# A change to a kernel

A Trainium2 kernel in raw Bass. Each change is traced through the code before it is run; then its result is given, and at the end why.

## The inputs

From the reference program:

~~~python
D_MODEL = 1024
BATCH = 1
SEQ = 256
DEPTH = 1
GRID_W = 64
CTX_LEN = 256
N_MIXERS = 2
N_HEADS = 16
HEAD_DIM = D_MODEL // N_HEADS
NA_MAX_ROWS = 8
NA_COLS = 16
POOL_SIZES = (2, 4, 8, 16)
N_POOL_GROUPS = len(POOL_SIZES)
POOL_GROUP_DIM = D_MODEL // N_POOL_GROUPS
N_EXPERTS = 32
TOP_K = 4
D_EXPERT = D_MODEL
SWIGLU_LIMIT = 7.0
SWIGLU_ALPHA = 1.702
RMS_EPS = 1e-6
N_ATTN_LAYERS = (DEPTH + N_MIXERS - 1) // N_MIXERS
N_POOL_LAYERS = DEPTH // N_MIXERS
kernel_name = 'hybrid_natten_pool_moe_dit'
_drawn_inputs = setup_inputs
def setup_inputs(seed: int = 0) -> dict:
    key = jax.random.key(seed)
    ks = jax.random.split(key, 20)
    f32 = jnp.float32
    D = D_MODEL
    nrm = lambda k, shape, s: jax.random.normal(k, shape, f32) * s
    return {
        'x': nrm(ks[0], (BATCH, SEQ, D), 1.0),
        'c': nrm(ks[1], (BATCH, D), 1.0),
        'ctx': nrm(ks[2], (BATCH, CTX_LEN, D), 1.0),
        'c_ctx': nrm(ks[3], (D,), 1.0),
        'ada_w': nrm(ks[4], (DEPTH, D, 6 * D), 0.5 * D ** -0.5),
        'ada_b': nrm(ks[5], (DEPTH, 6 * D), 0.02),
        'norm_g': 1.0 + nrm(ks[6], (DEPTH, 4, D), 0.05),
        'na_w_qkv': nrm(ks[7], (N_ATTN_LAYERS, D, 3 * D), D ** -0.5),
        'na_w_o': nrm(ks[8], (N_ATTN_LAYERS, D, D), D ** -0.5),
        'na_rpb': nrm(ks[9], (N_ATTN_LAYERS, N_HEADS, 2 * NA_MAX_ROWS - 1, 2 * NA_COLS - 1), 0.1),
        'pool_w': nrm(ks[10], (N_POOL_LAYERS, N_POOL_GROUPS, POOL_GROUP_DIM, POOL_GROUP_DIM), POOL_GROUP_DIM ** -0.5),
        'pool_b': nrm(ks[11], (N_POOL_LAYERS, N_POOL_GROUPS, POOL_GROUP_DIM), 0.02),
        'pool_scale': 1.0 + nrm(ks[12], (N_POOL_LAYERS, D), 0.1),
        'moe_w_router': nrm(ks[13], (DEPTH, D, N_EXPERTS), D ** -0.5),
        'moe_b_router': nrm(ks[14], (DEPTH, N_EXPERTS), 0.01),
        'moe_w_up': nrm(ks[15], (DEPTH, N_EXPERTS, D, 2 * D_EXPERT), D ** -0.5),
        'moe_b_up': nrm(ks[16], (DEPTH, N_EXPERTS, 2 * D_EXPERT), 0.02),
        'moe_w_down': nrm(ks[17], (DEPTH, N_EXPERTS, D_EXPERT, D), D_EXPERT ** -0.5),
        'moe_b_down': nrm(ks[18], (DEPTH, N_EXPERTS, D), 0.02),
    }
def setup_inputs(seed=0):
    import zlib
    import numpy as np
    out = dict(_drawn_inputs(seed))
    spreads = {}
    factors = {'na_rpb': 4.332, 'moe_b_up': 8.0, 'moe_b_down': 8.0, 'moe_b_router': 2.778}
    for name, (base, spread) in spreads.items():
        noise = np.random.default_rng([zlib.crc32(name.encode()), seed]).standard_normal(out[name].shape)
        drawn = base * np.exp(spread * noise) if base else spread * noise
        out[name] = __import__('jax').numpy.asarray(drawn.astype(out[name].dtype))
    for name, factor in factors.items():
        out[name] = (out[name] * factor).astype(out[name].dtype)
    return out
~~~

## The kernel

This version passes the check below. Parts that the changes do not touch are left out, as marked.

~~~python
from contextlib import ExitStack
import concourse.bass as bass
import numpy as np
from concourse import mybir
from concourse.alu_op_type import AluOpType as ALU
F32 = mybir.dt.float32
F32R = mybir.dt.float32r
BF16 = mybir.dt.bfloat16
I32 = mybir.dt.int32
ACT = mybir.ActivationFunctionType
AX = mybir.AxisListType
P = 128
D = 1024
TOK = 256
CTX = 256
KC = D // P
HEADS, HD = 16, 64
GRID_W, ROWS, WIN = 64, 4, 16
RPB_ROWS, RPB_COLS = 15, 31
E, TOPK = 32, 4
SLOTS = 64
MAX_EXTRA = (TOK * TOPK) // SLOTS - 1
NCOL = E + MAX_EXTRA + 1
EPS = 1e-6
NEG = -1.0e30
NOT_A_LOGIT = -3.0e38
LIMIT, ALPHA = 7.0, 1.702
HALF = 512
RING = 12
# ... lines 30 to 35 stand in the diff
        def sb(name, shape, dt=F32):
            return st.enter_context(nc.sbuf_tensor(name, shape, dt))
        def also(name, shape):
            with nc.sbuf_tensor(name, shape, F32R) as tensor:
                return tensor
        def sem(name):
            return st.enter_context(nc.semaphore(name))
        pair = [st.enter_context(nc.psum_tensor(f"pair{i}", [P, 2, HALF], F32)) for i in range(4)]
# ... lines 44 to 51 stand in the diff
        hT_mem = sb("hT_mem", [P, KC * 512])
# ... lines 53 to 62 stand in the diff
        v_round = also("v_round", [P, 4 * D])
        v_mem = sb("v_mem", [P, 4 * D])
        v = v_mem[:, :].rearrange("p (t d) -> p t d", t=4)
        xT = v_mem[:, 0:512].rearrange("p (j s) -> p j s", j=4)
        glu = v_mem[:, 512:1024]
        lin = v_mem[:, 1024:1536]
        sig = v_mem[:, 1536:2048]
        act = v_mem[:, 2048:2560]
        aT = v_mem[:, 2560:3072].rearrange("p (j s) -> p j s", j=4)
        y_high, y_low = v_round[:, 3072:3584], hT_low_mem[:, 512:1024]
        combT = v_round[:, 3584:3840].rearrange("p (t s) -> p t s", t=2)
        comb_gates = v_mem[:, 3840:4096]
        wr2 = v_mem[:, 3072:3328].rearrange("p (k e) -> p k e", k=KC)
        wr_shift = v_mem[:, 3328:3584].rearrange("p (k e) -> p k e", k=KC)
        part_logit = v_mem[:, 3584:3840].rearrange("p (t s) -> p t s", t=2)
        logit0, wr_sum, ident4 = v_mem[:, 3872:3904], v_mem[:, 3904:3936], v_mem[:, 3968:4000]
        scale2_col, shift2_col = v_mem[:, 3936:3944], v_mem[:, 3944:3952]
        tmp = v_mem[:, 0:2048].rearrange("p (t d) -> p t d", t=2)
        junk = v_mem[:, 2048:3072]
        mod_high, mod = [], []
        for i in range(4):
            mod_high.append(also(f"mod_high{i}", [P, D]))
            mod.append(sb(f"mod{i}", [P, D]))
        gate1, shift2, scale2, gate2 = mod
        h_high = [m[:, :].rearrange("p (k t) -> p k t", k=2) for m in mod_high]
        probs_mem = mod[2], mod[3]
# ... lines 89 to 95 stand in the diff
        wtmp = pT_mem[:, 0:2 * GRID_W].rearrange("p (i c) -> p i c", i=2)
        grow = pT_mem[0:2 * KC, 640:768]
        crow, csig = pT_mem[0:2 * KC, 768:896], pT_mem[0:2 * KC, 896:1024]
        small = pT_mem[:, 0:12 * E].rearrange("p (i e) -> p i e", e=E)
        pick = pT_mem[:, 384:512].rearrange("p (t s) -> p t s", t=2)
        gT = pT_mem[0:E, 768:768 + TOK]
        comb = pT_mem[:, 512:768].rearrange("p (t a s) -> p t a s", t=2, a=2)
        w_high = [pT_high[:, :], gain_high[:, :]]
        ident = sb("ident", [P, P])
        ones = sb("ones", [P, P])
        before = sb("before", [P, P])
# ... lines 107 to 110 left out
        wmask = sb("wmask", [P, GRID_W])
# ... lines 112 to 116 left out
        ssq = sb("ssq", [P, 4])
        ssq2 = sb("ssq2", [P, 2, 2])
        ssq3 = sb("ssq3", [P, 2])
        ssq4 = sb("ssq4", [P, 2])
        ms = sb("ms", [P, 8, 2])
        rstd = sb("rstd", [P, 8, 2])
        nmax = sb("nmax", [P, 2, 2])
        psum_p = sb("psum_p", [P, 2, 2])
# ... lines 125 to 135 stand in the diff
        owner3 = mod[1][0:3 * E, 576:576 + NCOL]
        bsel = mod[1][0:3 * E, 640:640 + SLOTS // 2].bitcast(BF16)
        gate_slot = sb("gate_slot", [P, 1])
        rank_col = sb("rank_col", [P, 2, NCOL])
        gate_col = sb("gate_col", [P, 2, NCOL])
        block_no = sb("block_no", [E, NCOL])
        whose_i = sb("whose_i", [1, NCOL], I32)
# ... lines 143 to 148 stand in the diff
        in_g0, gcol_ready, cols_ready = sem("in_g0"), sem("gcol_ready"), sem("cols_ready")
        rowsT_done, mod_dve, mod_act = sem("rowsT_done"), sem("mod_dve"), sem("mod_act")
        in_c, in_adab, in_x, in_ctx = sem("in_c"), sem("in_adab"), sem("in_x"), sem("in_ctx")
        in_router, in_gain, in_res = sem("in_router"), sem("in_gain"), sem("in_res")
        in_bdown, in_bup, out_done = sem("in_bdown"), sem("in_bup"), sem("out_done")
        in_bias = [sem(f"in_bias{i}") for i in range(BIAS_SLOTS)]
        pool_step = sem("pool_step")
        consts = sem("consts")
        dve_step = sem("dve_step")
        adab_zero = sem("adab_zero")
        c_sig, c_silu, c_T, cond_ready = sem("c_sig"), sem("c_silu"), sem("c_T"), sem("cond_ready")
        rows_ready, bc_done = sem("rows_ready"), sem("bc_done")
        bc_dve, bc_act = sem("bc_dve"), sem("bc_act")
        ssq_ready, ms_ready, rstd_ready = sem("ssq_ready"), sem("ms_ready"), sem("rstd_ready")
# ... lines 163 to 167 left out
        o_done, o_ready = sem("o_done"), sem("o_ready")
        wo_done, x1_ready, h2_ready = sem("wo_done"), sem("x1_ready"), sem("h2_ready")
        in_rows, colsT_done, wr_ready, logit0_done, logit0_ready = sem("in_rows"), sem("colsT_done"), sem("wr_ready"), sem("logit0_done"), sem("logit0_ready")
        x1T_done, x1T_ready, logit_done = sem("x1T_done"), sem("x1T_ready"), sem("logit_done")
        part_logit_done, part_logit_ready = sem("part_logit_done"), sem("part_logit_ready")
        mx_used = sem("mx_used")
# ... lines 174 to 178 left out
        tables_ready, rank_ready, bsel_ready, bup_split = sem("tables_ready"), sem("rank_ready"), sem("bsel_ready"), sem("bup_split")
# ... lines 180 to 184 left out
        aT_low, aT_high, aT_dve, aT_act = sem("aT_low"), sem("aT_high"), sem("aT_dve"), sem("aT_act")
        y_ready, y_split, slot_gates = sem("y_ready"), sem("y_split"), sem("slot_gates")
        part_done, acc_done = sem("part_done"), sem("acc_done")
        gated, fin_ready = sem("gated"), sem("fin_ready")
        def chunk_here(eng, n):
            eng.wait_ge(slot_in[n % RING], 16 * (n // RING + 1))
        def expert_chunk_here(eng, e, j):
            eng.wait_ge(expert_in[j], e * 16 + 16)
# ... lines 193 to 198 stand in the diff
            else:
                eng.wait_ge(proj_done, i + 1 - i // 8)
        def step_columns(s):
            what, k = s // KC, s % KC
            if what < 2:
                return (QK + k) % RING, slice(D * what, D * what + D)
            return (VV + k // 2) % RING, slice(D * (k % 2), D * (k % 2) + D)
        def token_rows(src):
            return src[0].rearrange("(t p) d -> p t d", p=P)
        def by_row(t):
            return t.rearrange("p (r c) -> p r c", c=GRID_W)
        def backwards(t):
            return by_row(t)[:, :, ::-1]
        def wchunk(n):
            return ring[:, n % RING, :]
        def wpair(n, i):
            return ring[:, (n + i // 2) % RING, D * (i % 2):D * (i % 2) + D]
        def load_bias(eng, h):
            s = h % BIAS_SLOTS
            for half in range(2):
                first = (h * RPB_ROWS + 5 - half) * RPB_COLS + 15 - (GRID_W - 1)
# ... lines 220 to 228 stand in the diff
        DUOS = HEADS
        MASK_AT = [5 + i for i in range(HEADS - BIAS_SLOTS)]
        BC_AT = [1, 3, 5, 7]
        ADA2_AT = 10
        block = st.enter_context(nc.Block())
        @block.sync
        def _(sp):
            ada_k = ada_w[0].rearrange("(k p) n -> k p n", p=P)
# ... lines 237 to 251 left out
            def load(n):
                if n >= RING:
                    sp.wait_ge(ring_free, n - RING + 1)
# ... lines 255 to 258 left out
                sp.dma_start(dst, src).then_inc(slot_in[n % RING], 16)
            sp.dma_start(tokens[:, 0:2, :], token_rows(x)).then_inc(in_x, 16)
            for n in range(4):
                load(n)
            sp.dma_start(tokens[:, 2:4, :], token_rows(ctx_in)).then_inc(in_ctx, 16)
            for n in range(4, ADA1):
                load(n)
            sp.wait_ge(tr_done, 8)
            for h in range(BIAS_SLOTS):
                load_bias(sp, h)
            for n in range(ADA1, WO):
                load(n)
            for h in range(BIAS_SLOTS, HEADS):
                sp.wait_ge(bias_used, 2 * ((h - BIAS_SLOTS) // 2 + 1))
                load_bias(sp, h)
            for n in range(WO, EXP):
                load(n)
            up_2k = w_up[0].rearrange("e (j p k) n -> e j p (k n)", p=P, k=2)
            down_4k = w_down[0].rearrange("e (j p k) n -> e j p (k n)", p=P, k=4)
# ... lines 278 to 294 stand in the diff
                    sp.wait_ge(fin_ready, 2 * t + (i + 1))
                    sp.dma_start(out[0][P * t:P * t + P, h], tmp[:, t, h]).then_inc(out_done, 16)
            sp.wait_ge(out_done, 64)
        @block.gpsimd
        def _(pool):
            g = nc.gpsimd
            n = 0
            g.memset(ones[:, :], 1.0).then_inc(pool_step, 1)
# ... lines 303 to 329 left out
            for j in range(2):
                pool.wait_ge(pool_step, 2 + j)
                g.iota(qcol[64 * j:64 * j + 64, :], [[0, 1]], base=GRID_W - 1, channel_multiplier=-1,
                       allow_small_or_imprecise_dtypes=True).then_inc(pool_step, 1)
            pool.wait_ge(pool_step, 4)
            g.iota(wmask[:, :], [[1, GRID_W]], base=0, channel_multiplier=0,
# ... lines 336 to 339 left out
            g.tensor_scalar(qcol[:, :], qcol[:, :], float(GRID_W - WIN), 0.0, ALU.min, ALU.add).then_inc(pool_step, 1)
# ... lines 341 to 343 left out
            g.tensor_scalar(wtmp[:, 0, :], wmask[:, :], 0.0, NEG, ALU.is_lt, ALU.mult).then_inc(pool_step, 1)
            g.tensor_scalar(wtmp[:, 1, :], wmask[:, :], float(WIN - 1), NEG, ALU.is_gt, ALU.mult).then_inc(pool_step, 1)
# ... lines 346 to 352 left out
            def gain_row(i):
                if i == 1:
                    pool.wait_ge(split_used, 24)
                else:
                    pool.wait_ge(bc_dve, 2 * i - 2)
                pool.dma_start(gain[:, :], norm_g[0][i:i + 1, :].to_broadcast([P, D])).then_inc(in_gain, 16)
            def mask_bias(h):
                s = h % BIAS_SLOTS
                pool.wait_ge(in_bias[s], 32 * (h // BIAS_SLOTS + 1))
                rows8 = bias[:, s, :].rearrange("p (i c) -> p i c", c=GRID_W)
                g.tensor_tensor(rows8, rows8, wmask[:, :].unsqueeze(1).to_broadcast([P, BIAS_ROWS, GRID_W]),
                                ALU.add).then_inc(bias_ready, 1)
            for h in range(BIAS_SLOTS):
                mask_bias(h)
            gain_row(1)
            for m in range(DUOS):
                pool.wait_ge(sum_inv, m + 1)
                for j in range(2):
                    pr = probs[2 * (m % 2) + j]
                    g.tensor_scalar(pr, pr, rinv[:, m % 2, j:j + 1], 1.0, ALU.mult, ALU.mult).then_inc(prob_ready, 1)
                if m in MASK_AT:
                    mask_bias(BIAS_SLOTS + MASK_AT.index(m))
# ... lines 375 to 382 left out
        def _(sc):
# ... lines 384 to 389 left out
            for r in range(2):
                sc.dma_start(adab[r:r + 97:32, :, :], ada_b[0].rearrange("(g j n) -> j g n", g=3, j=4)).then_inc(in_adab, 16)
# ... lines 392 to 398 left out
            for t in range(4):
                sc.wait_ge(in_x if t < 2 else in_ctx, 16)
                s.activation(kT_mem[:, D * t:D * t + D], tokens[:, t, :], ACT.Square,
# ... lines 402 to 409 left out
            for part in range(2):
                for k in range(1, KC, 2):
                    h = hT[:, k, TOK * part:TOK * part + TOK]
                    s.activation(h, h, ACT.Identity, bias=hcol[:, k % 4, k // 4, part:part + 1],
                                 scale=scol[:, k % 4, k // 4, part:part + 1]).then_inc(mod_act, 1)
            for i in range(0, 24, 2):
# ... lines 416 to 418 left out
                elif i < 16:
                    s.activation(kT[:, i - 8, :], bank[i % 8][:, :], ACT.Copy).then_inc(proj_act, 1)
                else:
                    s.activation(v[:, (i - 16) // 2, 0:HALF], bank[i % 8][:, :], ACT.Copy).then_inc(proj_act, 1)
            def take_shift2(i):
                sc.wait_ge(bc_done, 2 + i + 1)
                s.activation(shift2[:, HALF * i:HALF * i + HALF], bank[7][:, :], ACT.Copy).then_inc(bc_act, 1)
            def softmax_exp(m):
# ... lines 427 to 429 left out
                for j in range(2):
                    s.activation(probs[2 * (m % 2) + j], pair[m % 2][:, j, :], ACT.Exp, bias=nmax[:, m % 2, j:j + 1],
                                 accum_out=psum_p[:, m % 2, j:j + 1]).then_inc(exp_ready, 1)
            def take_probsT(m):
                sc.wait_ge(pT_done, m + 1)
                if m >= 2:
                    sc.wait_ge(o_done, m - 1)
# ... lines 437 to 439 left out
            def turn_rows(g, first_row):
                sc.wait_ge(rows_ready, g + 1)
                for j in range(2):
                    row = first_row + 32 * j
                    k = KC * (g - 1) + 4 * j
                    sc.dma_start(ada_rows[k:k + 4, :], adab[row:row + 1, g, :].rearrange("a (m p) -> a m p", p=P)).then_inc(in_rows, 16)
            for m in range(DUOS):
# ... lines 447 to 455 left out
            take_probsT(DUOS - 1)
            def take_exp_gate(t):
                sc.wait_ge(exp_gate_in, t + 1)
                s.activation(small[:, 8 + t, :], small[:, t, :], ACT.Exp, bias=nmax[:, 0, t:t + 1]).then_inc(exp_gate, 1)
            def take_x1T(t, half):
                i = 2 * t + half
                sc.wait_ge(x1T_done, i + 1)
                s.activation(x1T[:, 4 * half:4 * half + 4, P * t:P * t + P], bank[i][:, :].rearrange("p (k t) -> p k t", k=4),
                             ACT.Copy).then_inc(x1T_ready, 1)
# ... lines 465 to 475 stand in the diff
                for i in range(2):
                    if (t, i) != (1, 1):
                        sc.wait_ge(wo_done, 2 * t + i + 1)
                    else:
                        sc.wait_ge(ring_free, EXP)
# ... lines 481 to 486 stand in the diff
                sc.wait_ge(x1_ready, t + 1)
                sc.wait_ge(ssq_ready, 6 + 3 * t)
                s.activation(junk, x1[:, t, :], ACT.Square, accum_out=ssq3[:, t:t + 1]).then_inc(ssq_ready, 1)
            for half in range(2):
                take_x1T(1, half)
            take_part_logit(1)
            take_exp_gate(0)
# ... lines 494 to 506 left out
            def block_step(b, is_first=False):
                sc.wait_ge(combT_done, b + 1)
                if not is_first:
                    sc.wait_ge(combT_ready, b)
                    sc.wait_ge(y_split, b)
                s.activation(comb_gates, bank[4][:, 0:TOK], ACT.Copy, accum_out=gate_slot[:, :]).then_inc(slot_gates, 1)
                sc.wait_ge(glu_ready, b + 1)
                s.activation(sig, glu, ACT.Sigmoid, scale=ALPHA).then_inc(sig_ready, 1)
                take_xe(b + 1)
                sc.wait_ge(aT_high, b + 1)
                s.activation(aT[:, 2:4, :], bank[4][:, 0:TOK].rearrange("p (j s) -> p j s", j=2),
                             ACT.Copy).then_inc(aT_act, 1)
                take_xT(b + 1)
                sc.wait_ge(ring_free, b * PER + (EXP + PER))
                sc.wait_ge(slot_gates, b + 1)
                if not is_first:
# ... lines 523 to 529 stand in the diff
                sc.wait_ge(acc_done, last_block * 4 + (2 * t + 2))
                sc.wait_ge(ssq_ready, 10 + t)
                s.activation(junk, acc[:, t, :], ACT.Square,
                             accum_out=ssq4[:, t:t + 1]).then_inc(ssq_ready, 1)
        @block.vector
        def _(ve):
            d = nc.vector
            steps = [0]
# ... lines 538 to 541 left out
            d.memset(adab[:, :, :], 0.0).then_inc(adab_zero, 1)
            d.memset(condT[:, :, :], 0.0).then_inc(cond_ready, 1)
            ve.wait_ge(c_sig, 1)
            d.tensor_tensor(csig, csig, crow, ALU.mult).then_inc(c_silu, 1)
# ... lines 546 to 549 left out
            def mean_squares(k, src, cols):
                d.tensor_scalar(ms[:, k, 0:cols], src, 1.0 / D, EPS, ALU.mult, ALU.add).then_inc(ms_ready, 1)
            for part in range(2):
# ... lines 553 to 555 left out
                for t in range(2 * part, 2 * part + 2):
                    d.tensor_scalar(tokens[:, t, :], tokens[:, t, :], rstd[:, part, t % 2:t % 2 + 1], None,
                                    ALU.mult).then_inc(mod_ready, 1)
            def take_rows(g):
# ... lines 560 to 562 left out
                else:
                    ve.wait_ge(rowsT_done if g == 1 else bc_done, (1, 4)[g - 1])
                b = (0, 7, 7)[g]
                rows = adab[:, g, :]
# ... lines 567 to 572 left out
            for part in range(2):
                d.scalar_tensor_tensor(scol[:, :, :, part], cols[:, :, 2:4, part], 1.0, gains, ALU.add, ALU.mult).then_inc(cols_ready, 1)
# ... lines 575 to 577 left out
            def modulate_even(part, chunks=range(0, KC, 2)):
                for k in chunks:
                    h = hT[:, k, TOK * part:TOK * part + TOK]
                    d.tensor_scalar(h, h, scol[:, k % 4, k // 4, part:part + 1], hcol[:, k % 4, k // 4, part:part + 1],
                                    ALU.mult, ALU.add).then_inc(mod_dve, 1)
# ... lines 583 to 603 left out
            def take_projections(what):
                for i in range(8 * what + 1, 8 * what + 8, 2):
                    proj_here(ve, i)
                    if what == 0:
                        d.tensor_scalar(by_row(qT[:, i, :]), backwards(bank[i % 8][:, 0:TOK]), HD ** -0.5, None, ALU.mult).then_inc(proj_dve, 1)
                    elif what == 1:
                        d.tensor_copy(kT[:, i - 8, :], bank[i % 8][:, :]).then_inc(proj_dve, 1)
                    else:
                        d.tensor_copy(v[:, (i - 16) // 2, HALF:D], bank[i % 8][:, :]).then_inc(proj_dve, 1)
# ... lines 613 to 633 left out
            def make_gate1(i):
                ve.wait_ge(in_gain, 16)
                ve.wait_ge(bc_done, i + 1)
                h = slice(HALF * i, HALF * i + HALF)
                d.tensor_tensor(gate1[:, h], bank[7][:, :], gain[:, h], ALU.mult).then_inc(bc_dve, 1)
            def scores(m):
# ... lines 640 to 643 left out
                sl, b0 = pair[m % 2][:, :, 0:256], 2 * p % BIAS_SLOTS
                d.tensor_tensor(sl, sl, bias[:, b0:b0 + 2, 2 * GRID_W * (1 - t):2 * GRID_W * (1 - t) + 256], ALU.add).then_inc(bias_used, 1)
# ... lines 646 to 654 left out
            def take_o(p):
                ve.wait_ge(o_done, 2 * p + 2)
                d.tensor_copy(by_row(oT[:, p, :]), backwards(bank[6][:, 0:TOK])).then_inc(o_ready, 1)
            for m in range(DUOS):
# ... lines 659 to 669 left out
            invert(DUOS - 1)
            take_o(HEADS // 2 - 2)
            take_o(HEADS // 2 - 1)
            def scale_router():
                ve.wait_ge(in_router, 32)
                ve.wait_ge(colsT_done, 1)
                d.tensor_copy(shift2_col, bank[7][:, 0:KC])
                step(d.scalar_tensor_tensor(scale2_col, bank[7][:, KC:2 * KC], 1.0, gcol[:, KC:2 * KC], ALU.add, ALU.mult))
                d.tensor_tensor(wr2, wr[:, :, :], scale2_col.unsqueeze(2).to_broadcast([P, KC, E]), ALU.mult).then_inc(wr_ready, 1)
                step(d.tensor_tensor(wr_shift, wr[:, :, :], shift2_col.unsqueeze(2).to_broadcast([P, KC, E]), ALU.mult))
                d.tensor_scalar(ident4, slot_no[:, 0, 0:E], pmod[:, 0:1], 1.0, ALU.subtract, ALU.is_equal)
                d.tensor_reduce(wr_sum, wr_shift.rearrange("p k e -> p e k"), AX.X, ALU.add).then_inc(wr_ready, 1)
            scale_router()
            ve.wait_ge(in_gain, 32)
            for i in range(2):
# ... lines 685 to 690 stand in the diff
            step(d.tensor_copy(bup_part, bup))
# ... lines 692 to 702 stand in the diff
                ve.wait_ge(logit0_ready, 1)
                step(d.scalar_tensor_tensor(logit[:, t, :], bank[5 + 2 * t][:, 0:E], rstd[:, 3 + 2 * t, 0:1], logit0,
                                            ALU.mult, ALU.add))
                step(d.max(top[:, t, 0:8], logit[:, t, :]))
                d.tensor_scalar(nmax[:, 0, t:t + 1], top[:, t, 0:1], -1.0, None, ALU.mult).then_inc(exp_gate_in, 1)
                step(d.memset(top[:, t, TOPK:8], NOT_A_LOGIT))
                step(d.match_replace(rest[:, t, :], top[:, t, 0:8], logit[:, t, :], NOT_A_LOGIT))
                d.tensor_tensor(mask[:, t, :], rest[:, t, :], logit[:, t, :], ALU.not_equal).then_inc(mask_ready, 1)
            ve.wait_ge(in_res, 16)
            ve.wait_ge(bc_dve, 6)
            for t in range(2):
                for i in range(2):
                    ve.wait_ge(ssq_ready, 5 + 3 * t + i)
                    h = slice(HALF * i, HALF * i + HALF)
                    d.tensor_tensor(tmp[:, t, h], bank[4 + 2 * t + i][:, :], gate1[:, h], ALU.mult).then_inc(mx_used, 1)
                step(d.tensor_tensor(ssq2[:, t, 0:1], ssq2[:, t, 0:1], ssq2[:, t, 1:2], ALU.add))
                mean_squares(2 + 2 * t, ssq2[:, t, 0:1], 1)
                ve.wait_ge(mx_used, 2 * t + 2)
                if t == 1:
                    ve.wait_ge(logit0_done, 1)
                    d.tensor_tensor(logit0, bank[3][:, 0:E], br[:, :], ALU.add).then_inc(logit0_ready, 1)
                ve.wait_ge(rstd_ready, 3 + 2 * t)
                d.scalar_tensor_tensor(x1[:, t, :], tmp[:, t, :], rstd[:, 2 + 2 * t, 0:1], x1[:, t, :],
                                       ALU.mult, ALU.add).then_inc(x1_ready, 1)
# ... lines 727 to 729 left out
                step(d.tensor_tensor(h2[:, t, :], x1[:, t, :], scale2[:, :], ALU.mult))
# ... lines 731 to 733 left out
                d.scalar_tensor_tensor(h2[:, t, :], h2[:, t, :], rstd[:, 3 + 2 * t, 0:1], shift2[:, :],
                                       ALU.mult, ALU.add).then_inc(h2_ready, 1)
            choose(1)
            ve.wait_ge(rank_done, 1)
            d.scalar_tensor_tensor(rank_e, bank[0][:, 0:2 * E].rearrange("p (t e) -> p t e", t=2), 1.0, mask, ALU.add,
                                   ALU.mult).then_inc(rank_ready, 1)
# ... lines 740 to 744 left out
            def make_comb(ranks, gates, b):
                for t in range(2):
                    ins = d.tensor_scalar(comb[:, t, :, :], slot_no[:, :, :], ranks[:, t, bass.ds(b, 1)],
                                          gates[:, t, bass.ds(b, 1)], ALU.is_equal, ALU.mult)
# ... lines 749 to 752 left out
            for t in range(2):
                ve.wait_ge(mask_ready, t + 1)
                ve.wait_ge(exp_gate, t + 1)
                step(d.tensor_tensor(gate_e[:, t, :], gate_e[:, t, :], mask[:, t, :], ALU.mult))
                step(d.tensor_reduce(top[:, t, 10:11], gate_e[:, t, :], AX.X, ALU.add))
                step(d.reciprocal(top[:, t, 11:12], top[:, t, 10:11]))
                d.tensor_scalar(gate_e2[:, t, :], gate_e[:, t, :], top[:, t, 11:12], None, ALU.mult).then_inc(gates_ready, 1)
# ... lines 760 to 771 left out
            step(d.scalar_tensor_tensor(owner, place, 0.0, inside, ALU.is_ge, ALU.mult))
            d.scalar_tensor_tensor(base, place, -float(SLOTS), owner, ALU.mult, ALU.mult).then_inc(owner_ready, 1)
# ... lines 774 to 779 left out
            d.tensor_copy(ends_i[:, :], bank[6][0:1, 128:128 + E])
            d.tensor_copy(rank_col[:, :, :], bank[5][:, 0:2 * NCOL].rearrange("p (t b) -> p t b", t=2))
            ins = d.tensor_copy(gate_col[:, :, :], bank[5][:, 2 * NCOL:4 * NCOL].rearrange("p (t b) -> p t b", t=2))
            ins.then_inc(tables_ready, 1)
            ve.wait_ge(tables_ready, 1)
            def add_part(t, b, is_first=False, banks=(6, 7)):
                ve.wait_ge(part_done, b * 4 + (2 * t + 2))
                for n in range(2):
                    dst = acc[:, t, HALF * n:HALF * n + HALF]
                    if is_first:
# ... lines 790 to 792 left out
            def block_step(b, is_first=False):
                ve.wait_ge(gather_done, b + 1)
                make_pick(rank_col, b + 1)
                if not is_first:
                    ve.wait_ge(acc_done, b * 4)
                add_part(0, b, is_first)
                add_part(1, b, is_first)
                ve.wait_ge(slot_gates, b + 1)
                d.tensor_scalar(combT, comb_gates.rearrange("p (t s) -> p t s", t=2), 0.0, None, ALU.is_gt).then_inc(combT_ready, 1)
                ve.wait_ge(glu_done, b + 1)
                d.tensor_scalar(glu, bank[0][:, :], LIMIT, None, ALU.min).then_inc(glu_ready, 1)
                ve.wait_ge(glu_ready, b + 1)
                ve.wait_ge(sig_ready, b + 1)
                d.tensor_tensor(glu, glu, sig, ALU.mult).then_inc(pre_ready, 1)
                ve.wait_ge(ring_free, b * PER + (EXP + UPS))
                d.tensor_scalar(lin, bank[1][:, :], LIMIT, -LIMIT, ALU.min, ALU.max).then_inc(lin_ready, 1)
                ve.wait_ge(pre_ready, b + 1)
                ve.wait_ge(lin_ready, b + 1)
                d.scalar_tensor_tensor(act, lin, 1.0, glu, ALU.add, ALU.mult).then_inc(act_ready, 1)
                ve.wait_ge(aT_low, b + 1)
                d.tensor_copy(aT[:, 0:2, :], bank[5][:, 0:TOK].rearrange("p (j s) -> p j s", j=2)).then_inc(aT_dve, 1)
                make_bsel(b + 1)
                make_comb(rank_col, gate_col, b + 1)
# ... lines 816 to 822 stand in the diff
            def gate_rows(t):
                ve.wait_ge(acc_done, last_block * 4 + (2 * t + 2))
                d.tensor_tensor(tmp[:, t, :], acc[:, t, :], gate2[:, :], ALU.mult).then_inc(gated, 1)
            def last_mean(t):
                ve.wait_ge(ssq_ready, 11 + t)
                mean_squares(6 + t, ssq4[:, t:t + 1], 1)
            def finish(t):
                ve.wait_ge(gated, t + 1)
                ve.wait_ge(rstd_ready, 7 + t)
                for i in range(2):
                    h = slice(HALF * i, HALF * i + HALF)
                    d.scalar_tensor_tensor(tmp[:, t, h], tmp[:, t, h], rstd[:, 6 + t, 0:1], x1[:, t, h],
                                           ALU.mult, ALU.add).then_inc(fin_ready, 1)
            add_part(0, last_block, banks=LAST_BANKS[0])
            add_part(1, last_block, banks=LAST_BANKS[1])
# ... lines 838 to 844 left out
        def _(pe):
# ... lines 846 to 852 left out
            def transpose_tokens(i):
# ... lines 854 to 857 left out
                for j in range(4):
                    last = tr(bank[TR_BANK[i]][:, P * j:P * j + P], tokens[:, t, P * (k0 + j):P * (k0 + j) + P], ident[:, :])
                last.then_inc(tr_done, 1)
            def ada(g, b):
                for k in range(KC):
                    n = (ADA0, ADA1, ADA2)[g] + k
                    chunk_here(pe, n)
                    for j in range(4):
                        last = mm(bank[b][32 * j:32 * j + 32, :], condT[:, k, :], wchunk(n)[:, HALF * j:HALF * j + HALF],
# ... lines 867 to 871 left out
            def broadcast(g, jobs, banks):
                for (r, j), b in zip(jobs, banks):
                    mm(bank[b][:, :], sel[32 * j:32 * j + 32, r, :], adab[32 * j:32 * j + 32, g, :],
                       start=True, stop=True).then_inc(bc_done, 1)
            ada(0, 0)
            pe.wait_ge(rows_ready, 1)
            for m in range(4):
                last = tr(bank[1][:, P * m:P * m + P], adab[:, 0, P * m:P * m + P], ident[:, :])
            last.then_inc(rowsT_done, 1)
            for s in range(24):
# ... lines 882 to 890 left out
                for i in range(8):
# ... lines 892 to 894 left out
                    for part, (w, h) in enumerate(zip(w_parts, h_parts)):
# ... lines 896 to 898 left out
                        else:
                            t, j = i // 2, i % 2
                            out_, left, right = bank[i][:, :], h[:, P * t:P * t + P], w[:, HALF * j:HALF * j + HALF]
# ... lines 902 to 909 left out
            def score(m):
# ... lines 911 to 913 left out
                for j in range(2):
                    p0 = HD * j
                    last = mm(pair[m % 2][:, j, :], qT[p0:p0 + HD, p, P * t:P * t + P], kT[p0:p0 + HD, p, :],
# ... lines 917 to 926 left out
            def mix(m):
# ... lines 928 to 936 left out
                last.then_inc(o_done, 1)
# ... lines 938 to 942 left out
            for m in range(DUOS):
# ... lines 944 to 948 left out
                if m + 2 < DUOS:
                    score(m + 2)
                if m in BC_AT:
# ... lines 952 to 955 left out
                    elif i < 3:
                        pe.wait_ge(bc_dve, i)
# ... lines 958 to 962 left out
            transpose_probs(DUOS - 1)
            mix(DUOS - 2)
            mix(DUOS - 1)
# ... lines 966 to 968 left out
            tr(bank[7][:, 0:2 * KC], ada_rows[:, :], ident[0:2 * KC, 0:2 * KC]).then_inc(colsT_done, 1)
            pe.wait_ge(o_ready, HEADS // 2)
            for t in range(2):
                for i in range(2):
                    for k in range(KC):
# ... lines 974 to 977 left out
                        last = mm(bank[4 + 2 * t + i][:, :], oT[:, k, P * t:P * t + P],
                                  wpair(WO, k)[:, HALF * i:HALF * i + HALF], start=k == 0, stop=k == KC - 1)
# ... lines 980 to 983 left out
            pe.wait_ge(bc_dve, 6)
            pe.wait_ge(wr_ready, 2)
            mm(bank[3][:, 0:E], ones[:, :], wr_sum, start=True, stop=True).then_inc(logit0_done, 1)
            for t in range(2):
# ... lines 988 to 990 left out
                for i in range(2 * t, 2 * t + 2):
                    for j in range(4):
                        k = 4 * (i % 2) + j
                        last = tr(bank[i][:, P * j:P * j + P], x1[:, t, P * k:P * k + P], ident[:, :])
                    last.then_inc(x1T_done, 1)
                pe.wait_ge(mx_used, 2 * t + 2)
                for half in range(2):
                    pe.wait_ge(x1T_ready, 2 * t + half + 1)
                    for j in range(4):
                        k = 4 * half + j
                        last = mm(bank[4 + 2 * t][32 * j:32 * j + 32, 0:P], wr2[:, k, :], x1T[:, k, P * t:P * t + P],
# ... lines 1002 to 1012 left out
            def gather(b):
                pe.wait_ge(pick_ready, b + 1)
                for t in range(2):
                    for n in range(2):
                        last = mm(bank[3][64 * n:64 * n + 64, :], pick[:, t, :], h2[:, t, HALF * n:HALF * n + HALF],
# ... lines 1018 to 1053 left out
            def start_sums(t):
                pe.wait_ge(in_bdown, 16)
                if t == 0:
                    pe.wait_ge(tables_ready, 1)
                else:
                    pe.wait_ge(acc_done, 2)
                for n in range(2):
                    mm(bank[6 + n][:, :], gT[:, P * t:P * t + P], bdown[:, HALF * n:HALF * n + HALF],
                       start=True, stop=True).then_inc(part_done, 1)
            def combine(t, b, banks=(6, 7)):
                if banks == (6, 7):
                    pe.wait_ge(acc_done, b * 4 + 2 * t)
                for n in range(2):
                    mm(bank[banks[n]][:, :], combT[64 * n:64 * n + 64, t, :], y_high[64 * n:64 * n + 64, :],
                       start=True, stop=False)
# ... lines 1069 to 1077 stand in the diff
                                  w[:, c0:c0 + HALF], start=is_first and k == 0, stop=k == KC - 1)
                    return last
                def add_bias(half):
                    for n in range(2):
                        c0 = D * half + HALF * n
# ... lines 1083 to 1089 stand in the diff
                    last.then_inc(ring_free, 1)
                if not is_first:
                    pe.wait_ge(bsel_ready, b + 1)
                    add_bias(0)
                    add_bias(1)
                pe.wait_ge(xT_ready, b + 1)
                up_chunk(0)
                if is_first:
# ... lines 1098 to 1103 left out
                if is_first:
# ... lines 1105 to 1108 left out
                if is_first:
# ... lines 1110 to 1117 left out
                expert_chunk_here(pe, e, UPS - 1)
# ... lines 1119 to 1124 left out
                for j in range(2):
                    last = tr(bank[5][:, P * j:P * j + P], act[:, j:HALF:4], ident[:, :])
                last.then_inc(aT_low, 1)
                pe.wait_ge(slot_gates, b + 1)
                for j in range(2):
                    last = tr(bank[4][:, P * j:P * j + P], act[:, 2 + j:HALF:4], ident[:, :])
# ... lines 1131 to 1133 left out
                pe.wait_ge(aT_act, b + 1)
                for k in range(KC):
                    half, j = k // 4, k % 4
                    if j == 0:
                        expert_chunk_here(pe, e, UPS + half)
                    w = expert_chunk(UPS + half)[:, D * j:D * j + D]
                    for n in range(2):
                        last = mm(bank[2][64 * n:64 * n + 64, :], aT[:, j, 64 * half:64 * half + 64],
                                  w[:, HALF * n:HALF * n + HALF], start=k == 0, stop=k == KC - 1)
                    if j == 3:
# ... lines 1144 to 1153 stand in the diff
            combine(1, last_block, LAST_BANKS[1])
_INS = ["x", "c", "ctx", "c_ctx", "ada_w", "ada_b", "norm_g", "na_w_qkv", "na_w_o", "na_rpb", "moe_w_router",
        "moe_b_router", "moe_w_up", "moe_b_up", "moe_w_down", "moe_b_down"]
def kernel(**inputs):
    import concourse.bacc as bacc
    from concourse.bass_utils import run_bass_kernel_spmd
    nc = bacc.Bacc("TRN2", target_bir_lowering=False, num_devices=1)
    arrays, args = {}, []
# ... lines 1162 to 1165 left out
    args.append(nc.dram_tensor("out_x", (1, TOK, D), F32, kind="ExternalOutput").ap())
# ... lines 1167 to 1169 left out
~~~

## The check

Each version is built for the chip and then run in the instruction-level simulator with its race detector on. The run must end, and the outputs must be finite and agree with the reference within bounds. A version can fail by a data race, a semaphore race, a deadlock, NaN or inf, wrong values, a read of memory that it has not written, or a refusal by the build. The simulator fills memory that was never written with NaN and refuses most reads of bytes that still belong to an earlier tile.

## Change 1, to the kernel above

~~~diff
--- before.py
+++ after.py
@@ -30,6 +30,7 @@
 ADA0, QK, VV, ADA1, ADA2, WO, EXP = 0, 8, 16, 20, 28, 36, 40
 PER, UPS = 6, 4
 BIAS_SLOTS, BIAS_ROWS = 10, 6
+KEPT = 2
 def build(nc, x, c, ctx_in, c_ctx, ada_w, ada_b, norm_g, w_qkv, w_o, rpb, w_router, b_router,
           w_up, b_up, w_down, b_down, out):
     with ExitStack() as st:
@@ -44,8 +45,9 @@
         bank = [pair[i // 2][:, i % 2, :] for i in range(8)]
         ring_low = also("ring_low", [P, RING, 2048])
         ring = sb("ring", [P, RING, 2048])
-        tokens = sb("tokens", [P, 4, D])
-        bias = tokens[:, :, :].rearrange("p a d -> p (a d)")[:, 0:BIAS_SLOTS * BIAS_ROWS * GRID_W].rearrange(
+        kept = sb("kept", [P, 4, 2048])
+        tokens = kept[:, 0:2, :].rearrange("p (a b) n -> p a (b n)", a=1).rearrange("p a (t d) -> p (a t) d", t=4)
+        bias = kept[:, 0:2, :].rearrange("p a d -> p (a d)")[:, 0:BIAS_SLOTS * BIAS_ROWS * GRID_W].rearrange(
             "p (b c) -> p b c", c=BIAS_ROWS * GRID_W)
         hT_low_mem = also("hT_low", [P, KC * 512])
         hT_low = hT_low_mem[:, :].rearrange("p (k t) -> p k t", k=KC)
@@ -53,10 +55,9 @@
         hT = hT_mem[:, :].rearrange("p (k t) -> p k t", k=KC)
         oT = hT_mem[:, 0:2048].rearrange("p (k t) -> p k t", k=KC)
         acc = hT_mem[:, 2048:4096].rearrange("p (t d) -> p t d", t=2)
-        kT_mem = sb("kT_mem", [P, KC * 512])
-        kT = kT_mem[:, :].rearrange("p (k t) -> p k t", k=KC)
-        x1 = kT_mem[:, 0:2048].rearrange("p (t d) -> p t d", t=2)
-        x1T = kT_mem[:, 2048:4096].rearrange("p (k t) -> p k t", k=KC)
+        kT_mem = kept[:, 2:4, :].rearrange("p a d -> p (a d)")
+        kT = kT_mem.rearrange("p (k t) -> p k t", k=KC)
+        x1T = hT_mem[:, 0:2048].rearrange("p (k t) -> p k t", k=KC)
         q_mem = sb("q_mem", [P, KC * TOK])
         qT = q_mem[:, :].rearrange("p (k t) -> p k t", k=KC)
         h2 = q_mem[:, :].rearrange("p (t d) -> p t d", t=2)
@@ -89,7 +90,9 @@
         probs = [m[:, 512 * i:512 * i + 512] for m in probs_mem for i in range(2)]
         gain_high = also("gain_high", [P, D])
         gain = sb("gain", [P, D])
-        adab = sb("adab", [P, 3, HALF])
+        row_mem = sb("row_mem", [P, 2 * D])
+        adab = row_mem[:, 0:3 * HALF].rearrange("p (g n) -> p g n", g=3)
+        x1 = row_mem[:, :].rearrange("p (t d) -> p t d", t=2)
         pT_high = also("pT_high", [P, 1024])
         pT_mem = sb("pT_mem", [P, 1024])
         probsT = hT_mem[:, 2048:4096].rearrange("p (u k t) -> p u k t", u=4, k=4)
@@ -125,11 +128,11 @@
         rinv = sb("rinv", [P, 2, 2])
         wr = sb("wr", [P, KC, E])
         br = sb("br", [P, E])
-        bup = tokens[0:E, 0:2, :].rearrange("p a d -> p (a d)")
+        bup = hT_mem[0:E, 2048:4096]
         xe = hT_mem[:, 0:HALF]
-        bup_parts = tokens[:, 2, :].bitcast(BF16)[0:3 * E, :]
-        bup_part = hT_mem[0:E, 2048:3072].bitcast(BF16)
-        bdown = tokens[0:E, 3, :]
+        bup_parts = gain[:, :].bitcast(BF16)[0:3 * E, :]
+        bup_part = v_mem[0:E, 0:1024].bitcast(BF16)
+        bdown = mod[0][0:E, :]
         rank_e, gate_e2 = small[:, 6:8, :], small[:, 4:6, :]
         rT, blocks, first = mod[1][0:E, 0:TOK], mod[1][0:E, 256:260], mod[1][0:E, 260:261]
         owner, base, place, inside = (mod[1][0:E, a:a + NCOL] for a in (320, 384, 448, 512))
@@ -143,6 +146,7 @@
         ends_i = sb("ends_i", [1, E], I32)
         slot_in = [sem(f"slot_in{i}") for i in range(RING)]
         expert_in = [sem(f"expert_in{j}") for j in range(PER)]
+        kept_in = [sem(f"kept_in{j}") for j in range(KEPT)]
         ring_free = sem("ring_free")
         split_step, x_split, ctx_high, ctx_split = sem("split_step"), sem("x_split"), sem("ctx_high"), sem("ctx_split")
         w_split, split_used = sem("w_split"), sem("split_used")
@@ -193,6 +197,11 @@
         def expert_chunk(j):
             s = (EXP + 2 * j) % RING
             return ring[:, s:s + 2, :].rearrange("p s n -> p (s n)")
+        def kept_chunk(j):
+            return kept[:, 2 * j:2 * j + 2, :].rearrange("p s n -> p (s n)")
+        def blocks_up_to(eng, e):
+            eng.wait_ge(tables_ready, 1)
+            return eng.value_load(ends_i[0:1, e:e + 1], min_val=e + 1, max_val=e + 1 + MAX_EXTRA)
         def proj_here(eng, i):
             if i % 8 == 7:
                 eng.wait_ge(split_used, i + 1)
@@ -220,9 +229,6 @@
                 src = bass.AP(rpb.tensor, first, [[1, GRID_W], [RPB_COLS, BIAS_ROWS], [1, GRID_W]])
                 dst = bias[64 * half:64 * half + 64, s, :]
                 eng.dma_start(dst.rearrange("p (i c) -> p i c", i=BIAS_ROWS), src).then_inc(in_bias[s], 16)
-        def number_of_blocks(eng):
-            eng.wait_ge(tables_ready, 1)
-            return eng.value_load(ends_i[0:1, E - 1:E], min_val=E, max_val=E + MAX_EXTRA)
         LAST_BANKS = ((6, 7), (0, 1))
         TR_BANK = [2 + i % 6 for i in range(8)]
         BC1 = [(0, 0), (0, 1), (0, 2), (0, 3)]
@@ -278,17 +284,18 @@
             def load_expert(e, j):
                 src = (up_2k[bass.ds(e, 1), j] if j < UPS else down_4k[bass.ds(e, 1), j - UPS])
                 sp.dma_start(expert_chunk(j), src.rearrange("a p n -> (a p) n")).then_inc(expert_in[j], 16)
-            def expert(e, blocks_before):
-                for j in range(PER):
+            def expert(e, blocks_before, chunks=range(PER)):
+                for j in chunks:
                     sp.wait_ge(ring_free, blocks_before * PER + (EXP - PER + j + 1))
                     load_expert(e, j)
             for j in range(PER):
                 sp.wait_ge(ring_free, EXP - RING + 2 * j + 2)
                 load_expert(0, j)
             sp.wait_ge(tables_ready, 1)
-            with sp.Fori(1, E) as e:
+            with sp.Fori(1, E - 1) as e:
                 blocks_before = sp.value_load(ends_i[0:1, bass.ds(e - 1, 1)], min_val=1, max_val=E + MAX_EXTRA)
                 expert(e, blocks_before)
+            expert(E - 1, blocks_up_to(sp, E - 2), range(KEPT, PER))
             for t in range(2):
                 for i in range(2):
                     h = slice(HALF * i, HALF * i + HALF)
@@ -465,11 +472,16 @@
             def take_part_logit(t):
                 sc.wait_ge(part_logit_done, t + 1)
                 s.activation(part_logit[:, t, :], bank[4 + 2 * t][:, 0:P], ACT.Copy).then_inc(part_logit_ready, 1)
+            up_2k = w_up[0].rearrange("e (j p k) n -> e j p (k n)", p=P, k=2)
+            sc.wait_ge(o_done, DUOS)
+            sc.dma_start(bup, b_up[0]).then_inc(in_bup, 16)
+            sc.wait_ge(bc_done, 8)
+            sc.wait_ge(colsT_done, 1)
+            sc.dma_start(x1, token_rows(x)).then_inc(in_res, 16)
             sc.wait_ge(s_done, DUOS)
-            sc.dma_start(x1, token_rows(x)).then_inc(in_res, 16)
             sc.wait_ge(bias_used, DUOS)
-            sc.dma_start(bup, b_up[0]).then_inc(in_bup, 16)
-            sc.dma_start(bdown, b_down[0]).then_inc(in_bdown, 16)
+            for j in range(KEPT):
+                sc.dma_start(kept_chunk(j), up_2k[E - 1, j]).then_inc(kept_in[j], 16)
             for t in range(2):
                 if t == 1:
                     sc.wait_ge(ssq_ready, 7)
@@ -481,6 +493,8 @@
                     s.activation(junk[:, HALF * i:HALF * i + HALF], bank[4 + 2 * t + i][:, :], ACT.Square,
                                  accum_out=ssq2[:, t, i:i + 1]).then_inc(ssq_ready, 1)
                 if t == 1:
+                    sc.wait_ge(mx_used, 4)
+                    sc.dma_start(bdown, b_down[0]).then_inc(in_bdown, 16)
                     for half in range(2):
                         take_x1T(0, half)
                     take_part_logit(0)
@@ -523,7 +537,7 @@
                     sc.wait_ge(part_done, b * 4 + 4)
                 s.activation(y_high, bank[2][:, :], ACT.Copy, scale=gate_slot[:, 0:1]).then_inc(y_ready, 1)
             block_step(0, is_first=True)
-            last_block = number_of_blocks(sc)
+            last_block = blocks_up_to(sc, E - 1)
             with sc.Fori(1, last_block) as b:
                 block_step(b)
             for t in range(2):
@@ -685,6 +699,12 @@
                 ve.wait_ge(bc_done, 4 + i + 1)
                 h = slice(HALF * i, HALF * i + HALF)
                 d.scalar_tensor_tensor(scale2[:, h], bank[i][:, :], 1.0, gain[:, h], ALU.add, ALU.mult).then_inc(bc_dve, 1)
+            ve.wait_ge(in_gain, 48)
+            for i in range(2):
+                ve.wait_ge(bc_done, 6 + i + 1)
+                h = slice(HALF * i, HALF * i + HALF)
+                d.tensor_tensor(gate2[:, h], bank[2 + i][:, :], gain[:, h], ALU.mult).then_inc(bc_dve, 1)
+            ve.wait_ge(bc_dve, 6)
             ve.wait_ge(in_bup, 16)
             step(d.tensor_copy(bup_parts[0:E, :], bup))
             step(d.tensor_tensor(bup, bup, bup_parts[0:E, :], ALU.subtract))
@@ -692,11 +712,6 @@
             step(d.tensor_tensor(bup, bup, bup_part, ALU.subtract))
             d.tensor_copy(bup_parts[E:2 * E, :], bup_part)
             d.tensor_copy(bup_parts[2 * E:3 * E, :], bup).then_inc(bup_split, 1)
-            ve.wait_ge(in_gain, 48)
-            for i in range(2):
-                ve.wait_ge(bc_done, 6 + i + 1)
-                h = slice(HALF * i, HALF * i + HALF)
-                d.tensor_tensor(gate2[:, h], bank[2 + i][:, :], gain[:, h], ALU.mult).then_inc(bc_dve, 1)
             logit, top, rest, gate_e, mask = (small[:, 2 * i:2 * i + 2, :] for i in (0, 1, 3, 4, 5))
             def choose(t):
                 ve.wait_ge(logit_done, t + 1)
@@ -816,7 +831,7 @@
                 ve.wait_ge(y_ready, b + 1)
                 d.scalar_tensor_tensor(y_low, bank[2][:, :], gate_slot[:, 0:1], y_high, ALU.mult, ALU.subtract).then_inc(y_split, 1)
             block_step(0, is_first=True)
-            last_block = number_of_blocks(ve)
+            last_block = blocks_up_to(ve, E - 1)
             with ve.Fori(1, last_block) as b:
                 block_step(b)
             ve.wait_ge(acc_done, last_block * 4)
@@ -1069,9 +1084,11 @@
                 for n in range(2):
                     mm(bank[banks[n]][:, :], combT[64 * n:64 * n + 64, t, :], y_low[64 * n:64 * n + 64, :],
                        start=False, stop=True).then_inc(part_done, 1)
-            def block_step(b, e, is_first=False):
+            def block_step(b, e, is_first=False, is_last_expert=False):
                 def up(half, k):
-                    w = expert_chunk(k // 2)[:, 2 * D * (k % 2):2 * D * (k % 2) + 2 * D]
+                    j = k // 2
+                    chunk = kept_chunk(j) if is_last_expert and j < KEPT else expert_chunk(j)
+                    w = chunk[:, 2 * D * (k % 2):2 * D * (k % 2) + 2 * D]
                     for n in range(2):
                         c0 = D * half + HALF * n
                         last = mm(bank[half][64 * n:64 * n + 64, :], xT[:, k % 4, 64 * (k // 4):64 * (k // 4) + 64],
@@ -1083,7 +1100,10 @@
                         mm(bank[half][64 * n:64 * n + 64, :], bsel, bup_parts[:, c0:c0 + HALF],
                            start=not is_first, stop=False)
                 def up_chunk(j):
-                    expert_chunk_here(pe, e, j)
+                    if is_last_expert and j < KEPT:
+                        pe.wait_ge(kept_in[j], 16)
+                    else:
+                        expert_chunk_here(pe, e, j)
                     for k in (2 * j, 2 * j + 1):
                         up(0, k)
                         last = up(1, k)
@@ -1144,10 +1164,13 @@
                         last.then_inc(ring_free, 1)
             pe.wait_ge(bup_split, 1)
             block_step(0, 0, is_first=True)
-            last_block = number_of_blocks(pe)
-            with pe.Fori(1, last_block) as b:
+            last_block = blocks_up_to(pe, E - 1)
+            last_expert = blocks_up_to(pe, E - 2)
+            with pe.Fori(1, last_expert) as b:
                 e = pe.value_load(whose_i[0:1, bass.ds(b, 1)], min_val=0, max_val=E - 1)
                 block_step(b, e)
+            with pe.Fori(last_expert, last_block) as b:
+                block_step(b, E - 1, is_last_expert=True)
             pe.wait_ge(y_split, last_block)
             pe.wait_ge(combT_ready, last_block)
             combine(0, last_block, LAST_BANKS[0])
~~~

### Trace

1. Hunks in order.
- `KEPT = 2`.
- `kept` [P,4,2048] replaces `tokens` and `kT_mem`; `tokens` and `bias` view rows 0:2, `kT_mem` views rows 2:4.
- `x1T` moves to `hT_mem[:, 0:2048]`.
- `row_mem` [P,2048] holds `adab` and `x1`.
- `bup` goes to `hT_mem[0:E, 2048:4096]`, `bup_parts` to `gain`, `bup_part` to `v_mem[0:E, 0:1024]`, `bdown` to `mod[0]`.
- New semaphores `kept_in[0..1]`; new helpers `kept_chunk` and `blocks_up_to`.
- SP: the loop ends at E-1, and the last expert loads chunks 2..5 only.
- Scalar: new DMA order and waits, with `bdown` issued after `mx_used` 4.
- Vector: gate2 is computed before the bias split.
- PE: the block loop is divided at `last_expert`.

2. Shapes. `kept[:, 0:2, :]` is 4096 contiguous fp32 per partition. The two rearranges give [P,1,4096] and then [P,4,1024]. `bias` takes 10*6*64 = 3840 of them. `kept_chunk(j)` is [P,4096], and `up_2k[E-1, j]` is [128, 2*2048], the same. `bup` is [32,2048] against `b_up[0]`, also [32,2048]. `gain` as BF16 is [P,2048], cut to 96 rows. `v_mem[0:E, 0:1024]` as BF16 is [32,2048]. `bdown` is [32,1024]. All agree.

3. Space. `tokens` 16 + `kT_mem` 16 becomes `kept` 32 KiB; `adab` 6 KiB becomes `row_mem` 8 KiB. Growth is 2 KiB. The large tensors are ring 96, kept 32, hT 16, q 8, v 16, mod 16, gain 4, row 8, pT 4 = 200 KiB, and the printed small ones add about 4.4 KiB. Lines 107-110 and 112-116 hold the remaining allocations, so the total cannot be formed. The Trainium skill (SBUF) puts usable space at about 208 KiB; some risk remains open here.

4. May the x1 load overwrite `adab`? Readers outside DVE are PE's transposes of `adab[:, 0]`, ahead of the broadcasts in PE's order, the broadcasts, and the `turn_rows` DMAs. Scalar does `sc.wait_ge(bc_done, 8)`: gate1 uses 1-2, shift2 3-4, scale2 5-6, gate2 7-8, so all broadcasts have finished. `colsT_done` 1 comes from the transpose of all 16 rows of `ada_rows`, which needs the four row DMAs; their wait lies in left-out lines. DVE writes of `adab` precede the broadcasts. This closes on the printed lines.

5. `bup` over `probsT`: `sc.wait_ge(o_done, DUOS)` with one increment per `mix`, 16 in all. Every read of `probsT` is over. `acc` takes the same bytes later, first written by DVE in `add_part`, after DVE's own split. PE reads only `bup_parts`, not `bup`.

6. `kept` DMAs: chunk 0 covers tokens/bias, chunk 1 covers kT. They follow `s_done` 16 (last read of `kT`) and `bias_used` 16 (last DVE read of `bias`, after Pool's masks and the bias loads). Token transposes came before through `tr_done`. Does anything printed write these bytes afterwards? `x1`, `x1T`, `bup`, `bup_parts` and `bdown` all left. None does.

7. `x1T` over `oT`: the first `take_x1T(0, half)` follows `sc.wait_ge(mx_used, 4)`. `mx_used` 4 follows `ssq_ready` 9, whose squares read banks 6 and 7 after `wo_done` and `ring_free` 40; all output-projection matmuls are complete. Is the new wait a cycle? `ssq_ready` runs 4 at the start, 5, 6 at t=0, 7 for x1, then 8, 9. DVE at t=1 waits for 8 and 9, both issued before scalar's wait. `choose(0)` waits for `logit0_ready`, incremented only after DVE's fourth tmp product, so it cannot sit before it. No cycle.

8. `xe` is `hT_mem[:, 0:HALF]`, now on `x1T` too. Could `xe` be written while logits still read `x1T`? `xe` is filled from gather results; `gather` waits for `pick_ready`, which descends from the logits, and PE issues the logit matmuls first. The Trainium skill (TensorE) says MATMULs complete in program order. `y_low` at 512:1024 is later still.

9. DVE order. gate2 needs `in_gain` 48. `gain_row(3)` waits for `bc_dve` 4 = gate1's two plus scale2's two, all issued earlier on DVE. Pool's lines 375-382, which place that call, are left out. After gate2, `bc_dve` is 6 and DVE waits for it before writing `bup_parts` over `gain`, so reads have completed. No printed later read of `gain` exists. `bup_part` in `v_mem[0:E, 0:1024]` overwrites `v` after `take_o` saw `o_done` 16. `tmp` writes the same place later on the same in-order engine, behind further waits.

10. `bdown` over gate1: the four reads of gate1 are exactly the four `mx_used` increments, and the DMA follows `mx_used` 4. `start_sums` waits for `in_bdown` 16. `mod[0]` has no printed later use.

11. Last expert, SP side. For e in 1..30 all six chunks load. For e=31, j=2..5: wait is `blocks_before*6 + 34 + j + 1`. With blocks_before 31 and j=2 this is 223; block 30's chunk 2 raises `ring_free` to 40+180+3 = 223. Correct. `expert_in[2..5]` reach 16*32 = 512, and PE waits for 31*16+16 = 512. `expert_in[0..1]` stop at 496, where PE instead waits for `kept_in[j]` 16.

12. PE loops. First loop: b=1..ends[30]-1, experts from `whose_i`. Second: b=ends[30]..ends[31]-1, all of expert 31. Minimum case 31 and 32: one trip, b=31. Maximum 46 and 47 match `max_val=e+1+MAX_EXTRA`, 46 and 47. `up_chunk` still increments `ring_free` for kept chunks, so `b*PER` counts in scalar and DVE hold: 6 per block. `up` reads `kept_chunk` for k=0..3 and ring chunks for k=4..7, and `up_chunk` makes the same division. A repeated block finds `kept` unchanged. Epilogue waits use `last_block` as before. The second loop starts at a register value; the Trainium skill does not say whether the builder refuses this, and nothing printed shows that it does.

13. Weighing: the riskiest new access is the `x1T` write over `oT`, closed by `sc.wait_ge(mx_used, 4)`; next is `x1` over `adab`, closed by `bc_done` 8 and `colsT_done`. Residual doubt is in the space total and in the register loop start, both build refusals. The forecast is that the version passes.

Verdict before the run: it passes the check (chance of passing: 77 in 100).

### Result

The version failed with a data race.

~~~text
RaceCondition: Single-core race (core 0)
WRITE(v_mem) without proper synchronization with prior op READ(v_mem) which is DVE instruction #171, but this WRITE is only synchronized with DVE instructions through #170.
Prior Instruction I-1141 : DVE TensorCopy wait:S[dve_step]>=35 out=[dt.bfloat16@gain_set+65536:[[2048, 32], [1, 2048]]] in=[dt.bfloat16@v_mem_set:[[8192, 32], [1, 2048]]] 
Current Instruction I-1146 : DVE TensorTensor wait:S[ssq_ready]>=5 out=[dt.float32@v_mem_set:[[4096, 128], [1, 512]]] in=[dt.float32@pair2_set:[[1024, 128], [1, 512]], dt.float32@mod0_set:[[1024, 128], [1, 512]]] op=AluOpType.mult  update:S[mx_used]++1
~~~

## Trying a fix

The message sets a DVE write of `v_mem`, the first `tmp` product (wait `ssq_ready` 5, banks of `pair2`, input `mod0`), against the earlier DVE copy #171, which reads `bup_part` and writes `bup_parts[E:2 * E, :]`. That copy is not wrapped in `step` and carries no increment, so DVE has waited only through #170. The change moved `bup_part` from `hT_mem` to `v_mem[0:E, 0:1024]`, under `tmp[:, 0, :]`, which makes the missing wait matter. The `in_res`, `bc_dve` and `ssq_ready` waits prove nothing about #171. A repair must wait for its completion before `tmp`. The next copy already increments `bup_split`; a wait there covers both final copies, including the read of `bup` that `acc` later overwrites, and leaves the `dve_step` counts alone.

~~~diff
--- before.py
+++ after.py
@@ -713,4 +713,5 @@
             d.tensor_copy(bup_parts[E:2 * E, :], bup_part)
             d.tensor_copy(bup_parts[2 * E:3 * E, :], bup).then_inc(bup_split, 1)
+            ve.wait_ge(bup_split, 1)
             logit, top, rest, gate_e, mask = (small[:, 2 * i:2 * i + 2, :] for i in (0, 1, 3, 4, 5))
             def choose(t):
~~~

DVE now observes its last split copy, and with it the earlier read of `bup_part`, before any `tmp` write. Waiting on the last of several copies matches the use of `tables_ready`. No cycle arises, since the increment comes from an earlier DVE instruction, and no count or allocation changes. The build has evidently passed, so space and the register loop start seem settled. A later race over the moved tensors, or in the divided expert loop, could still be hidden. Chance of passing: 82 in 100.

The patched version passed the check.

The run bears out the cause and shows that the checker accepts the increment of the copy after #171 as covering both; the patched version was not run on a chip. The patch puts a real wait between the read and the overwrite; by the model given below, a chip already holds the overwrite until the read has finished. Putting the unincremented copy in `step` is another place to mend, untried.

## Why change 1 failed

The deciding rule is the checker's, as the message shows it: order on one Vector queue does not count as ordering a read before a later overwrite. A wait on an increment carried by the reader or by a later compute instruction of that queue does. Before the change, `bup_part` lay clear of `tmp`; the next printed writer of its bytes was `acc`, after Vector had waited for later steps of its own.

On a chip, the Trainium skill's Vector page models an instruction as held until all earlier ones finish when its output quadrant differs from the last. I-1141 writes from partition 32 and the next copy from partition 64, so that copy is held, and I-1146, back at partition 0, is held too. By that model the read has finished and only the checker objects; no chip run shows it.

The trace in hindsight. Step 9 went wrong: "`tmp` writes the same place later on the same in-order engine, behind further waits." It found the exact overlap, then assumed that queue order and any waits sufficed, without asking which wait covers the reader. In the failing version only PE waited for `bup_split`. `bc_dve` 6 counts increments issued before the split, now that gate2 precedes it, and `in_res` and `ssq_ready` come from scalar's DMA and activations. Step 13 carried the error on: it left this overlap out of the risks and confined the residual doubt to build refusals. Step 4 also claimed too much with "This closes on the printed lines": by its own words the wait for the four row DMAs lies in left-out lines, though the patched run bears its result out.

The space doubt of step 3 and the loop-start doubt of step 12 are answered for the build and simulator by the patched version, which keeps both.

To carry over. When a scratch operand moves to memory that the same Vector queue later overwrites, find the semaphore increment on its last reader or on a later compute instruction of that queue and the wait on it before the overwrite, or an explicit drain between the two. The checker does not accept queue order or unrelated waits in its place.
